# A change to a kernel

A Trainium2 kernel in raw Bass. Each change is traced through the code before it is run; then its result is given, and at the end why.

## The inputs

From the reference program:

~~~python
D_MODEL = 1024
BATCH = 1
SEQ = 1024
DEPTH = 1
DEC_BATCH = 1
DEC_SEQ = 32
PAST_LEN = 1024
CHUNK = 64
D_MIX = D_MODEL
RET_HEADS = 4
RET_DK = 128
RET_DV = 128
HG_HEADS = 4
HG_DK = 128
HG_DV = 128
RET_QK = RET_HEADS * RET_DK
RET_W = RET_HEADS * RET_DV
HG_QK = HG_HEADS * HG_DK
HG_W = HG_HEADS * HG_DV
IN_SIZES = (RET_QK, RET_QK, RET_W, RET_W, HG_QK, HG_QK, HG_W, HG_W)
D_IN = RET_QK * 2 + RET_W * 2 + HG_QK * 2 + HG_W * 2
N_GROUPS = 4
EXP_PER_GROUP = 4
N_EXPERTS = N_GROUPS * EXP_PER_GROUP
TOP_K = 2
D_EXPERT = 512
ROPE_BASE = 10000.0
EPS = 1e-6
kernel_name = "hymba_retention_hgrn2_hmoe_stream_step"
_drawn_inputs = setup_inputs
def setup_inputs(seed: int = 0) -> dict:
    key = jax.random.key(seed)
    ks = jax.random.split(key, 24)
    f32 = jnp.float32
    D = D_MODEL
    n = lambda k, shape, s: jax.random.normal(k, shape, f32) * s
    return {
        'x_prompt': n(ks[0], (BATCH, SEQ, D), 1.0),
        'x_sample': n(ks[1], (DEC_BATCH, DEC_SEQ, D), 1.0),
        'c_prompt': n(ks[2], (BATCH, D), 1.0),
        'c_sample': n(ks[3], (DEC_BATCH, D), 1.0),
        'state_ret': n(ks[4], (DEPTH, DEC_BATCH, RET_HEADS, RET_DK, RET_DV), 1.0),
        'state_hgrn': n(ks[5], (DEPTH, DEC_BATCH, HG_HEADS, HG_DK, HG_DV), 1.0),
        'W_ada': n(ks[6], (DEPTH, D, 6 * D), 0.5 * D ** -0.5),
        'b_ada': n(ks[7], (DEPTH, 6 * D), 0.02),
        'norm1_g': 1.0 + n(ks[8], (DEPTH, D), 0.02),
        'norm2_g': 1.0 + n(ks[9], (DEPTH, D), 0.02),
        'W_in': n(ks[10], (DEPTH, D, D_IN), D ** -0.5),
        'ret_norm_g': 1.0 + n(ks[11], (DEPTH, RET_W), 0.02),
        'hgrn_norm_g': 1.0 + n(ks[12], (DEPTH, HG_W), 0.02),
        'hgrn_lb_logits': n(ks[13], (DEPTH + 1, HG_QK), 0.5),
        'W_out': n(ks[14], (DEPTH, D_MIX, D), D_MIX ** -0.5),
        'W_router_group': n(ks[15], (DEPTH, D, N_GROUPS), D ** -0.5),
        'b_router_group': n(ks[16], (DEPTH, N_GROUPS), 0.01),
        'W_router_expert': n(ks[17], (DEPTH, D, N_EXPERTS), D ** -0.5),
        'b_router_expert': n(ks[18], (DEPTH, N_EXPERTS), 0.01),
        'W_gate_e': n(ks[19], (DEPTH, N_EXPERTS, D, D_EXPERT), D ** -0.5),
        'W_up_e': n(ks[20], (DEPTH, N_EXPERTS, D, D_EXPERT), D ** -0.5),
        'W_down_e': n(ks[21], (DEPTH, N_EXPERTS, D_EXPERT, D), D_EXPERT ** -0.5),
        'final_norm_g': 1.0 + n(ks[22], (D,), 0.02),
    }
def setup_inputs(seed=0):
    import zlib
    import numpy as np
    out = dict(_drawn_inputs(seed))
    spreads = {}
    factors = {'norm1_g': 2.866,
     'norm2_g': 5.837,
     'ret_norm_g': 8.0,
     'hgrn_norm_g': 8.0,
     'b_router_group': 8.0,
     'b_router_expert': 27.949,
     'final_norm_g': 7.836}
    for name, (base, spread) in spreads.items():
        noise = np.random.default_rng([zlib.crc32(name.encode()), seed]).standard_normal(out[name].shape)
        drawn = base * np.exp(spread * noise) if base else spread * noise
        out[name] = __import__('jax').numpy.asarray(drawn.astype(out[name].dtype))
    for name, factor in factors.items():
        out[name] = (out[name] * factor).astype(out[name].dtype)
    return out
~~~

## The kernel

This version passes the check below. Parts that the changes do not touch are left out, as marked.

~~~python
from contextlib import ExitStack
import numpy as np
import concourse.bass as bass
from concourse import mybir
F32 = mybir.dt.float32
F32R = mybir.dt.float32r
I32 = mybir.dt.int32
ALU = mybir.AluOpType
ACT = mybir.ActivationFunctionType
AX = mybir.AxisListType.X
P = 128
D = 1024
KD = D // P
# ... lines 14 to 16 left out
NTOK = SEQ + DEC
NP_T = SEQ // P
NT = NP_T + 1
# ... lines 20 to 22 left out
N_GROUPS = 4
PER_GROUP = 4
NE = N_GROUPS * PER_GROUP
F = 512
# ... lines 27 to 32 stand in the diff
W_OUT_AT = (4, 5, 0, 1, 2, 3, 4, 5)
UNIT_AT = (2560, 1536, 3584, 2048, 0, 512, 1024, 3072)
SLOTS = 2 * NTOK
ROWS = SLOTS + NT * P
PIECE = NTOK // 3
SCALE = float(np.float32(128.0) ** np.float32(-0.5))
LEVELS = (64, 32, 16, 8, 4, 2, 1)
SMALL = 5
# ... lines 41 to 47 stand in the diff
CONSTS = {**KEPT, **TABLES, **LATE}
N_KEPT, N_TABLES = sum(KEPT.values()), sum(TABLES.values())
AT = {name: at for part in (KEPT, TABLES, LATE) for name, at in zip(part, np.cumsum([0, *part.values()]).tolist())}
def width(i):
    return P if i < NP_T else DEC
def constants():
    f = np.float32
    c = {}
    c["ident"] = np.eye(P)
# ... lines 57 to 67 left out
    c["q_decay"] = np.broadcast_to(np.exp((j[None, None] + 1.0) * lg[None, :, None]), (P, HEADS, P))
    full, short = np.exp((P - 1.0 - j)[:, None] * lg), np.exp(np.maximum(DEC - 1.0 - j, 0)[:, None] * lg)
    c["k_decay"] = np.stack([full, short], -1) * SCALE
    c["s_decay"] = np.broadcast_to(np.stack([np.exp(P * lg), np.exp(DEC * lg)], -1), (P, HEADS, 2))
    m, l = np.arange(P)[:, None] % 32, np.arange(32)[None, :]
    masks = [(m // (2 * h) == l // (2 * h)) & (m % (2 * h) < h) & (l % (2 * h) >= h) for h in LEVELS[2:]]
    c["level_mask"] = np.stack([*masks, m == l], 1)
    m, l = np.arange(P)[:, None], np.arange(P)[None, :]
    c["own_block"] = m // 32 == l // 32
# ... lines 77 to 82 stand in the diff
    return np.concatenate([np.asarray(c[k], f).reshape(P, -1) for k in CONSTS], 1)
class Shared:
    def const(self, name, a=0, b=None):
        b = CONSTS[name] if b is None else b
        return (self.consts if name in KEPT else self.tables)[:, AT[name] + a:AT[name] + b]
def allocate(nc, ctx, phase):
    def sb(name, shape, dt=F32):
        return ctx.enter_context(nc.sbuf_tensor(f"{phase}_{name}", shape, dt))
    def ps(name, shape):
        return ctx.enter_context(nc.psum_tensor(f"{phase}_{name}", shape, F32))
    def sem(name):
        return ctx.enter_context(nc.semaphore(f"{phase}_{name}"))
    return sb, ps, sem
def carry(e, idle):
    e.sem_inc(idle, 1)
def f32(ap):
    return ap.bitcast(F32)
def phase_condition(nc, s):
    with ExitStack() as ctx:
        sb, ps, sem = allocate(nc, ctx, "condition")
        XB = 4
# ... lines 104 to 119 left out
        x_in = [sem(f"x_in{n}") for n in range(XB)]
        w_in = [sem(f"w_in{n}") for n in range(2)]
        c_silu, cols_t, cols_done = sem("c_silu"), sem("cols_t"), sem("cols_done")
        root_done, xn_done, xt_done = sem("root_done"), sem("xn_done"), sem("xt_done")
        xlow, xhigh = sem("xlow_copied"), sem("xhigh_copied")
        ada_done, ada_copied, mod_t, gain_done = sem("ada_done"), sem("ada_copied"), sem("mod_t"), sem("gain_done")
        h_done, hi_done, lo_done = sem("h_done"), sem("hi_done"), sem("lo_done")
# ... lines 127 to 130 left out
        ident = s.const("ident")
# ... lines 132 to 134 left out
        def _(sp):
            def x_tile(i):
                if i >= XB:
                    sp.wait_ge(xt_done, i - XB + 1)
                src = a["x_prompt"][0, i * P:(i + 1) * P, :] if i < NP_T else a["x_sample"][0]
                sp.dma_start(xt[0:width(i), i % XB, :], src).then_inc(x_in[i % XB], 16)
# ... lines 141 to 149 left out
            sp.dma_start(ident, a["consts"][:, AT["ident"]:AT["ident"] + P]).then_inc(const_in, 16)
            split = [(0, 8, a["c_prompt"][0]), (8, 16, a["c_sample"][0]), (16, 32, a["b_ada"][0, 0:2 * D]),
# ... lines 152 to 154 left out
            for lo, hi, src in split:
                sp.dma_start(rows[lo:hi, :], src.rearrange("(k p) -> k p", p=P)).then_inc(rows_in, 16)
# ... lines 157 to 173 left out
        def _(act):
            def copy_low(i):
                w = width(i)
                act.wait_ge(xt_done, i + 1)
                act.activation(h32[:, 0:4, i * P:i * P + w], ps_x[2 * (i % 2)][:, :, 0:w], ACT.Copy).then_inc(xlow, 1)
            def shifted(k, step):
                act.activation(h32[:, k, 0:SEQ], h32[:, k, 0:SEQ], ACT.Identity, scale=gain[:, k, 0:1],
                               bias=mod_col[:, k, 0:1]).then_inc(hi_done, 1)
                act.wait_ge(hi_done, step)
            def high(k):
                act.activation(s.h_hi[:, k, 0:SEQ], h32[:, k, 0:SEQ], ACT.Copy).then_inc(hi_done, 1)
            def high_parts(g):
# ... lines 186 to 189 left out
                act.activation(s.h_hi[:, k:k + 4, SEQ:NTOK], s.h_sample[:, k:k + 4, :], ACT.Copy).then_inc(hi_done, 1)
# ... lines 191 to 202 left out
            for i in range(NT):
                w = width(i)
                act.wait_ge(x_in[i % XB], 16 * (i // XB + 1))
# ... lines 206 to 224 left out
        def _(pe):
# ... lines 226 to 234 left out
            def turn_x(i):
# ... lines 236 to 243 left out
                last.then_inc(xt_done, 1)
# ... lines 245 to 265 left out
            pe.transpose(ps_mod[:, 0:56], rows[:, :], ident[0:56, 0:56]).then_inc(cols_t, 1)
# ... lines 267 to 281 left out
        def _(dve):
# ... lines 283 to 373 left out
def phase_mixers(nc, s):
    R = HEADS
    with ExitStack() as ctx:
        sb, ps, sem = allocate(nc, ctx, "mixers")
        raw = s.raw.rearrange("p u (k n) -> p u k n", k=KD)
        w_hi = sb("w_hi", [P, KD, 4, P], F32R)
# ... lines 380 to 400 left out
        turned = sb("turned", [P, 3, P])
# ... lines 402 to 419 left out
        ps_o = ps("ps_o", [P, 4, P])
# ... lines 421 to 423 left out
        wide, ps_cum, ps_a = ps_lv[:, 256:384], ps_lv[:, 384:512], ps_tr[:, 3, :]
        lv = ps_lv[:, 0:(SMALL + 1) * 32].rearrange("p (s l) -> p s l", l=32)
        raw_in = [sem(f"raw_in{n}") for n in range(4)]
        hi_done, lo_done, t_done, t_read = sem("hi_done"), sem("lo_done"), sem("t_done"), sem("t_read")
# ... lines 428 to 452 left out
        ident = s.const("ident")
# ... lines 454 to 462 left out
        def _(sp):
# ... lines 464 to 509 left out
            def late_stores(g):
                val = lambda v: v if isinstance(v, int) else sp.snap(v)
                head, after, added = val(g * 1), val(g * 9 + (9 + PRIMED)), val(g * 1 + (1 + PRIMED))
# ... lines 513 to 548 left out
        def _(pool):
# ... lines 550 to 576 left out
        def _(act):
            def split(u, raws, before):
                act.wait_ge(raw_in[u % 4], raws + 16 * (u // 4 + 1))
                if before is not None:
                    act.wait_ge(*before)
                act.activation(high_of(u), raw[:, u % 4], ACT.Copy).then_inc(hi_done, 1)
# ... lines 583 to 738 left out
        def _(pe):
# ... lines 740 to 935 left out
        def _(dve):
            def split(u, units):
                dve.wait_ge(hi_done, units + (u + 1))
                dve.tensor_tensor(low_of(u), raw[:, u % 4], f32(high_of(u)), ALU.subtract).then_inc(lo_done, 1)
# ... lines 940 to 942 left out
            with dve.Fori(0, R) as g:
# ... lines 944 to 957 left out
                def queries(i):
# ... lines 959 to 963 left out
                    lo = 0 if w == P else 2
                    dve.tensor_tensor(q_in[:, b, 0:w], decay[:, 8, 0:w], q, ALU.mult)
                    dve.tensor_tensor(q_lv[:, lo:7, 0:w], decay[:, 1 + lo:8, 0:w],
                                      q.unsqueeze(1).broadcast_to([P, 7 - lo, w]), ALU.mult).then_inc(ql_done, 1)
# ... lines 968 to 983 left out
                def state(i):
# ... lines 985 to 997 left out
                    dve.scalar_tensor_tensor(out=st[:, 1, :], in0=st[:, 1, :], scalar=last_f[:, i % 2:i % 2 + 1],
                                             in1=ps_s[:, 1, :], op0=ALU.mult, op1=ALU.add).then_inc(s_done, 1)
                def gated(i):
# ... lines 1001 to 1017 left out
                def scored(i):
# ... lines 1019 to 1029 left out
                    if w < P:
                        dve.tensor_reduce(a_hg[0:w, b, 0:w], levels, AX, ALU.add).then_inc(ah_done, 1)
                    else:
                        dve.tensor_reduce(a_dg[:, b, :], levels, AX, ALU.add).then_inc(summed, 1)
# ... lines 1034 to 1042 left out
                def rotary(i):
# ... lines 1044 to 1054 left out
                    pair = lambda t, half: t[0:w].rearrange("p (c a) d -> p c a d", a=2)[:, :, half, :]
# ... lines 1056 to 1091 left out
def phase_output(nc, s):
    with ExitStack() as ctx:
        sb, ps, sem = allocate(nc, ctx, "output")
        raw = s.raw
        w_rest = sb("w_hi", [P, KD - (CHUNKS - RAW), D], F32R)
        w_hi = [(s.w_in_more[:, k] if k < CHUNKS - RAW else w_rest[:, k - (CHUNKS - RAW)]) for k in range(KD)]
# ... lines 1098 to 1112 left out
        ps_o = [ps(f"ps_o{b}", [P, 2, 512]) for b in range(2)]
        ps_t = ps("ps_t", [P, KD, P])
        ps_l = ps("ps_l", [P, 512])
        ps_r = ps("ps_r", [P, 512])
        raw_in = [sem(f"raw_in{n}") for n in range(2)]
        o_in, x_in = [sem(f"o_in{n}") for n in range(2)], [sem(f"x_in{n}") for n in range(2)]
        rows_in, route_in = sem("rows_in"), sem("route_in")
        hi_done, lo_done, ohi_done, olo_done = sem("hi_done"), sem("lo_done"), sem("ohi_done"), sem("olo_done")
        gain_done, mm_done, gated, added, h_stored = (sem("gain_done"), sem("mm_done"), sem("gated"), sem("added"),
                                                      sem("h_stored"))
        root_done, rstd_step, scaled, h2_done = (sem("root_done"), sem("rstd_step"), sem("scaled"),
                                                 sem("h2_done"))
# ... lines 1125 to 1135 stand in the diff
        one_g = sb("one_group", [P, 3, 4])
        one_e = sb("one_expert", [P, 2, 3, 4])
        col = sb("col", [P, 3])
        group_w = sb("group_w", [P, 3])
        top = sb("top", [P, 2, 3])
        by_expert = sb("by_expert", [P, 3, NE])
        chosen = sb("chosen", [P, 2, NT, NE])
        both = sb("both", [P, NT, NE])
# ... lines 1144 to 1156 stand in the diff
        extra = sb("extra", [P, NE])
        tiles = sb("tiles", [P, NE + 1])
        slot_f = sb("slot_f", [P, 2, NT])
        block = ctx.enter_context(nc.Block(no_gpsimd_drain=True))
# ... lines 1161 to 1166 stand in the diff
                w = width(i)
                if i >= 2:
                    sp.wait_ge(olo_done, i - 1)
                src = s.o_scr.rearrange("(k p) t -> p k t", p=P)[:, :, i * P:i * P + w]
                sp.dma_start(o_raw[:, i % 2, :, 0:w], src).then_inc(o_in[i % 2], 16)
            def x_tile(i):
# ... lines 1173 to 1175 left out
                sp.dma_start(x_old[0:width(i), i % 2, :], src).then_inc(x_in[i % 2], 16)
# ... lines 1177 to 1184 left out
            sp.dma_start(mod[0][:, 0:1], mod_row(0)[:, 0:1].broadcast_to([P, 1, D])).then_inc(x_in[0], 16)
            o_tile(2)
            sp.dma_start(mod[0][:, 1:3], mod_row(0)[:, 1:3].broadcast_to([P, 2, D])).then_inc(rows_in, 16)
            sp.dma_start(gain[:, :], a["norm2_g"].broadcast_to([P, D])).then_inc(rows_in, 16)
            x_tile(1)
            sp.wait_ge(lo_done, KD)
            sp.dma_start(mod[1][0:DEC], mod_row(1).broadcast_to([DEC, 3, D])).then_inc(rows_in, 16)
# ... lines 1192 to 1195 left out
            sp.dma_start(b_route[:, 0:4], a["b_router_group"].broadcast_to([P, 4])).then_inc(route_in, 16)
            sp.dma_start(b_route[:, 4:20], a["b_router_expert"].broadcast_to([P, NE])).then_inc(route_in, 16)
            sp.wait_ge(cleared, 1)
            sp.dma_start(s.list_scr.rearrange("(p n) o -> p (n o)", p=P), no_token[:, :]).then_inc(list_clear, 16)
            for i in range(NT):
# ... lines 1201 to 1206 left out
                sp.dma_start(s.h_scr[i * P:i * P + w, :], h2[0:w, i % 2, :]).then_inc(h_stored, 16)
# ... lines 1208 to 1213 left out
            sp.wait_ge(mm_done, 2 * NT)
            for c in range(RAW, CHUNKS):
                load_chunk(sp, s, 0, c, s.more[:, c - RAW], prefetched)
            sp.dma_start(s.x_scr, x_dec[:, :]).then_inc(h_stored, 16)
            sp.wait_ge(h_stored, 16 * NT + 16)
            sp.wait_ge(prefetched, 32 * CHUNKS)
        @block.gpsimd
        def _(pool):
            pool.memset(no_token[:, :], 0).then_inc(cleared, 1)
# ... lines 1223 to 1235 stand in the diff
            def o_high(i):
                w = width(i)
                act.wait_ge(o_in[i % 2], 16 * (i // 2 + 1))
                if i >= 2:
                    act.wait_ge(mm_done, 2 * (i - 1))
                act.activation(o_hi[:, i % 2, :, 0:w], o_raw[:, i % 2, :, 0:w], ACT.Copy).then_inc(ohi_done, 1)
            def turned(i):
# ... lines 1243 to 1247 left out
            def exponentials(group):
                lo, hi = GROUPS[group]
                for n in range(2):
                    act.wait_ge(less_max, 2 * group + n + 1)
                    act.activation(probs[:, n, 0:hi - lo], probs[:, n, 0:hi - lo], ACT.Exp).then_inc(exp_done, 1)
            for k in range(KD):
                if k >= 6:
                    act.wait_ge(raw_in[k - 6], 16)
                act.activation(w_hi[k], raw[:, W_OUT_AT[k]], ACT.Copy).then_inc(hi_done, 1)
                if k == 1:
                    o_high(0)
            for i in range(NT):
# ... lines 1260 to 1273 left out
                act.activation(rstd[0:w, i:i + 1], rstd[0:w, i:i + 1], ACT.Exp, scale=-0.5).then_inc(root_done, 1)
                for group, (_, end) in enumerate(GROUPS[:-1]):
                    if i == end:
# ... lines 1277 to 1282 stand in the diff
                w = width(i)
                pe.wait_ge(h2_done, i + 1)
                pe.wait_ge(t_read, i)
                for k in range(KD):
                    last = pe.transpose(ps_t[:, k, 0:w], h2[0:w, i % 2, k * P:(k + 1) * P], ident[0:w, 0:w])
                last.then_inc(t_done, 1)
            def score(i):
                w = width(i)
                pe.wait_ge(t_read, i + 1)
                pe.wait_ge(l_read, i)
# ... lines 1293 to 1296 left out
            def count(group):
                pe.wait_ge(both_done, group + 1)
                pe.wait_ge(slots_done, group + 1)
# ... lines 1300 to 1303 left out
                last.then_inc(counted, 1)
            for i in range(NT):
                w, b = width(i), i % 2
                pe.wait_ge(olo_done, i + 1)
                if i >= 2:
                    pe.wait_ge(gated, i - 1)
                order = [(c, k) for c in range(2) for k in range(KD)] if i else [(c, k) for k in range(KD) for c in range(2)]
                for c, k in order:
# ... lines 1312 to 1315 left out
                        hi, lo = o_hi[:, b, k, 0:w], o_lo[:, b, k, 0:w]
# ... lines 1317 to 1324 left out
                        if k == KD - 1:
                            last.then_inc(mm_done, 1)
# ... lines 1327 to 1329 left out
                    score(i - 1)
                for group, (_, end) in enumerate(GROUPS[:-1]):
                    if i == end + 1 == NT - 1:
# ... lines 1333 to 1342 stand in the diff
                w = width(i)
                dve.wait_ge(ohi_done, i + 1)
                dve.tensor_tensor(o_lo[:, i % 2, :, 0:w], o_raw[:, i % 2, :, 0:w], f32(o_hi[:, i % 2, :, 0:w]),
                                  ALU.subtract).then_inc(olo_done, 1)
            steps = [0]
            def then(ins):
                steps[0] += 1
                ins.then_inc(route, 1)
                dve.wait_ge(route, steps[0])
            def wide(t, n=4):
                return t.unsqueeze(2).broadcast_to([*t.shape, n])
# ... lines 1354 to 1361 left out
            def softmax(group, N, n, src):
                p, c = probs[:, n, 0:N], col[:, 0:N]
                then(dve.tensor_reduce(c, src, AX, ALU.max))
                dve.tensor_tensor(p, src, wide(c), ALU.subtract).then_inc(less_max, 1)
# ... lines 1366 to 1369 left out
            def add_bias(i):
                w = width(i)
                dve.wait_ge(l_done, i + 1)
                dve.tensor_tensor(logits[0:w, i, :], ps_l[0:w, 0:20], b_route[0:w, :], ALU.add).then_inc(l_read, 1)
            def choose(group):
                lo, hi = GROUPS[group]
                N, T = hi - lo, slice(lo, hi)
                dve.wait_ge(l_read, hi)
# ... lines 1378 to 1387 left out
                then(dve.scalar_tensor_tensor(out=p, in0=one_e[:, 0, 0:N], scalar=-2.0, in1=p,
                                              op0=ALU.mult, op1=ALU.add))
                pick(N, one_e[:, 1, 0:N], top[:, 1, 0:N], p)
                for c in range(2):
                    last = dve.tensor_tensor(view(chosen[:, c, T]), of_group,
                                             one_e[:, c, 0:N].unsqueeze(2).broadcast_to([P, N, 4, 4]), ALU.mult)
                then(last)
                if hi == NT:
                    for a_, b_ in ((DEC, 2 * DEC), (2 * DEC, P)):
# ... lines 1397 to 1402 stand in the diff
                        then(last)
                last.then_inc(both_done, 1)
                c = col[:, 0:N]
                then(dve.tensor_tensor(c, top[:, 0, 0:N], top[:, 1, 0:N], ALU.add))
                then(dve.reciprocal(c, c))
                then(dve.tensor_tensor(c, c, group_w[:, 0:N], ALU.mult))
                then(dve.tensor_tensor(s.weight[:, :, T], top[:, :, 0:N], c.unsqueeze(1).broadcast_to([P, 2, N]),
                                       ALU.mult))
            def enter(group):
                lo, hi = GROUPS[group]
                N, T = hi - lo, slice(lo, hi)
                def of_chosen(out, table):
# ... lines 1415 to 1428 stand in the diff
                row, b = NE * COLS, beyond[:, :, 0:N]
                then(dve.scalar_tensor_tensor(out=p1, in0=r, scalar=float(row), in1=p0, op0=ALU.mult, op1=ALU.add))
                dve.tensor_scalar(b, n_p, 1.0, float((REST - P) * row), ALU.min, ALU.mult)
                then(dve.scalar_tensor_tensor(out=p0, in0=n_p, scalar=float(1 - REST * row), in1=p1,
                                              op0=ALU.mult, op1=ALU.add))
                dve.tensor_tensor(entry[:, :, T], p0, b, ALU.add).then_inc(slots_done, 1)
            then(dve.memset(logits[:, :, :], 0.0))
            for t in (both, before, rank_of, chosen[:, 0], chosen[:, 1]):
                then(dve.memset(t[:, :, :], 0.0))
            dve.tensor_copy(token[:, :], s.const("token")).then_inc(slots_done, 1)
            for k in range(KD):
                dve.wait_ge(hi_done, k + 1)
                dve.tensor_tensor(w_lo[:, k], raw[:, W_OUT_AT[k]], f32(w_hi[k]), ALU.subtract).then_inc(lo_done, 1)
# ... lines 1442 to 1444 left out
            def norm_rows(q, rows):
                dve.wait_ge(rows_in, 48)
                dve.scalar_tensor_tensor(out=mod[q][0:rows, 2], in0=mod[q][0:rows, 2], scalar=1.0,
                                         in1=gain[0:rows, :], op0=ALU.add, op1=ALU.mult).then_inc(gain_done, 1)
                dve.wait_ge(gain_done, q + 1)
            for i in range(NT):
# ... lines 1451 to 1455 left out
                if i == 0:
                    dve.wait_ge(x_in[0], arrived)
                dve.wait_ge(mm_done, 2 * i + 2)
                dve.tensor_tensor(x_new, ps_o[b][0:w].rearrange("p c d -> p (c d)"), mod[q][0:w, 0],
                                  ALU.mult).then_inc(gated, 1)
                dve.wait_ge(gated, i + 1)
                dve.wait_ge(x_in[b], arrived)
                dve.tensor_tensor(x_new, x_new, x_old[0:w, b, :], ALU.add).then_inc(added, 1)
# ... lines 1464 to 1470 left out
                if i >= 2:
                    dve.wait_ge(t_done, i - 1)
                    dve.wait_ge(h_stored, 16 * (i - 1))
                dve.wait_ge(root_done, 3 * i + 3)
                seed = rstd[0:w, i:i + 1]
                dve.scalar_tensor_tensor(out=newton[0:w], in0=mean_sq[0:w, i:i + 1], scalar=s.eps[0:w, :], in1=seed,
                                         op0=ALU.add, op1=ALU.mult).then_inc(rstd_step, 1)
# ... lines 1478 to 1486 left out
                dve.tensor_tensor(h2[0:w, b, :], h2[0:w, b, :], mod[q][0:w, 1], ALU.add).then_inc(h2_done, 1)
# ... lines 1488 to 1491 left out
                for group, (_, end) in enumerate(GROUPS[:-1]):
                    if i == end + 1 == NT - 1:
                        enter(group)
                for group, (_, end) in enumerate(GROUPS[:-1]):
                    if i == end:
                        choose(group)
            add_bias(NT - 1)
# ... lines 1499 to 1505 stand in the diff
            then(dve.tensor_tensor(over[:, :, :], n_of[:, :].unsqueeze(2).broadcast_to([P, NE, COLS - 1]),
                                   s.const("limits").unsqueeze(1).broadcast_to([P, NE, COLS - 1]), ALU.is_gt))
            then(dve.tensor_reduce(extra[:, :], over[:, :, :], AX, ALU.add))
            then(dve.memset(tiles[:, 0:1], 0.0))
            then(dve.tensor_tensor_scan(tiles[:, 1:NE + 1], ones[:, 0:NE], extra[:, :], 0.0, ALU.mult, ALU.add))
# ... lines 1511 to 1531 stand in the diff
        h_hi = sb("h_hi", [P, KF, P], F32R)
        h_lo = sb("h_lo", [P, KF, P], F32R)
        y = sb("y", [P, D])
# ... lines 1535 to 1540 left out
        ps_h = ps("ps_h", [P, 4, P])
        ps_y = ps("ps_y", [P, 2, 512])
        ps_r = ps("ps_rest", [P, 512])
        lists = sb("lists", [P, NE * COLS], I32)
# ... lines 1545 to 1551 stand in the diff
                                                    sem("rest_stored"))
        block = ctx.enter_context(nc.Block(no_gpsimd_drain=True))
        a = s.args
        ident = s.const("ident")
        def val(e, v):
            return v if isinstance(v, int) else e.snap(v)
        def plan(e, at, most):
            at = slice(at, at + 1) if isinstance(at, int) else bass.ds(at, 1)
            return e.value_load(s.plan[0:1, at], min_val=0, max_val=most)
        def rests(e, x):
            return plan(e, val(e, x + 32), COLS - 1), plan(e, val(e, x + 65), 2 * NTOK // REST)
        def experts(e, tile):
            with e.Fori(0, NE - 1) as x:
                tile(x)
# ... lines 1566 to 1574 stand in the diff
                    if c % 2 == 0:
                        split = sp.snap(x * PAIRS + (c // 2 + 1 - PAIRS))
                        turned = sp.snap(before * 4 + (PRIMED - 2 if c < 8 else PRIMED))
                        sp.wait_ge(lo_done, split)
                        carry(sp, idle)
                        sp.wait_ge(rest_pe, turned)
                        carry(sp, idle)
                    load_chunk(sp, s, sp.snap(x * 1), c, raw[c], raw_in[c // 2])
            turned = sp.snap(plan(sp, 64 + NE, 2 * NTOK // REST) * 4 + PRIMED)
            sp.wait_ge(lo_done, NE * PAIRS)
            sp.wait_ge(rest_pe, turned)
            carry(sp, idle)
            sp.dma_start(raw[2 * EARLY], s.mod_scr[0:1, 3 * D:4 * D].broadcast_to([P, D])).then_inc(raw_in[EARLY], 16)
            sp.dma_start(raw[2 * EARLY + 1], a["final_norm_g"].unsqueeze(0).broadcast_to([P, D])).then_inc(raw_in[EARLY], 16)
        @block.gpsimd
        def _(pool):
            for semaphore in (y_done, hid_done, rest_pe, rest_act):
                pool.sem_inc(semaphore, PRIMED)
            pool.wait_ge(lists_in, 16)
            def gather(column, rows, n):
                pool.tensor_copy(index[0:rows, :], lists[0:rows, column]).then_inc(index_done, 1)
                pool.wait_ge(index_done, n)
                if not isinstance(n, int):
                    carry(pool, idle)
                pool.indirect_dma_start(out=x_rows[0:rows, :], out_offset=None, in_=s.h_scr[:, :],
                                        in_offset=bass.IndirectOffsetOnAxis(ap=index[0:rows, 0:1], axis=0))\
                    .then_inc(x_in, 16)
            def gather_rests(x, first):
                m = plan(pool, val(pool, x + 32), COLS - 1)
                before = plan(pool, val(pool, x + 64), 2 * NTOK // REST)
                with pool.If(m > 0):
                    with pool.Fori(0, m) as j:
                        pool.wait_ge(xt_done, 1 if first else val(pool, x))
# ... lines 1608 to 1615 stand in the diff
                    return
                after = pool.snap(x + 1)
                gather_rests(after, False)
                turned = plan(pool, pool.snap(x + 66), 2 * NTOK // REST)
# ... lines 1620 to 1626 stand in the diff
            pool.wait_ge(rest_stored, all_rests)
            carry(pool, idle)
            pool.wait_ge(y_stored, 16 * (NE + 1))
            for i in range(EARLY):
                w = width(i)
                for c in range(2):
                    pool.indirect_dma_start(out=raw[2 * i + c][0:w, :], out_offset=None, in_=s.y_scr[0:SLOTS, :],
                                            in_offset=bass.IndirectOffsetOnAxis(ap=s.slot[0:w, c, i:i + 1], axis=0))\
                        .then_inc(s.row_sets[SET_OF[i]], 16)
        @block.scalar
        def _(act):
            def split(x, p):
                if isinstance(x, int):
                    act.wait_ge(raw_in[p], 64)
                else:
                    act.wait_ge(raw_in[p], act.snap(x * 64 + 64))
                    act.wait_ge(used, act.snap(x * CH + (2 * p + 2 - CH)))
                act.activation(w_hi[:, 2 * p:2 * p + 2], raw_pair[p], ACT.Copy).then_inc(hi_done, 1)
            def x_high(x):
                act.wait_ge(xt_done, val(act, x + 1))
                for n in range(2):
                    act.activation(x_hi[:, 4 * n:4 * n + 4, :], ps_x[n][:, :, :], ACT.Copy).then_inc(xhi_done, 1)
# ... lines 1649 to 1651 left out
            def rest_in(r):
                rest_step(r, 1)
                act.activation(rest_x.rearrange("p k t -> p (k t)"),
                               ps_x[0].rearrange("p k t -> p (k t)")[:, 0:KD * REST], ACT.Copy).then_inc(rest_act, 1)
# ... lines 1656 to 1658 left out
            def rest_turned(r):
                rest_step(r, 3)
                act.activation(rest_h[:, :], ps_x[1][:, 0, :], ACT.Copy).then_inc(rest_act, 1)
            def rest_out(x, r, j):
                first = plan(act, x, 2 * NTOK)
# ... lines 1664 to 1667 left out
                act.activation(rest_y[:, :], ps_r[:, 256:512], ACT.Copy).then_inc(rest_act, 1)
# ... lines 1669 to 1682 left out
            def tile(x):
                last = isinstance(x, int)
                after = None if last else act.snap(x + 1)
                def pair(p):
                    if not last:
                        split(after, p)
                def silu(n):
                    act.wait_ge(used, val(act, x * CH + 4 * (n + 1)))
# ... lines 1691 to 1714 left out
                if not last:
                    x_high(after)
                pair(4)
                start = plan(act, x, 2 * NTOK)
                row = act.snap(start, min_val=0, max_val=SLOTS)
                act.wait_ge(used, val(act, x * CH + CH))
                act.wait_ge(y_stored, val(act, x * 16 + 16))
                act.activation(y[:, :], ps_y.rearrange("p m n -> p (m n)"), ACT.Copy).then_inc(y_done, 1)
                pair(5)
                act.wait_ge(y_done, val(act, x + (1 + PRIMED)))
# ... lines 1725 to 1742 stand in the diff
        def _(dve):
            def split(x, p):
                dve.wait_ge(hi_done, val(dve, x * PAIRS + (p + 1)))
                dve.tensor_tensor(w_lo[:, 2 * p:2 * p + 2], raw_pair[p], f32(w_hi[:, 2 * p:2 * p + 2]),
                                  ALU.subtract).then_inc(lo_done, 1)
            def x_low(x):
                for n in range(2):
                    dve.wait_ge(xhi_done, val(dve, x * 2 + (n + 1)))
                    last = dve.tensor_tensor(x_lo[:, 4 * n:4 * n + 4, :], ps_x[n][:, :, :],
                                             f32(x_hi[:, 4 * n:4 * n + 4, :]), ALU.subtract)
                last.then_inc(xlo_done, 1)
            def rest_product(x):
                m = plan(dve, val(dve, x + 32), COLS - 1)
                before = plan(dve, val(dve, x + 64), 2 * NTOK // REST)
                with dve.If(m > 0):
                    with dve.Fori(0, m) as j:
                        dve.wait_ge(rest_act, dve.snap((before + j) * 4 + (PRIMED + 2)))
# ... lines 1760 to 1762 left out
            def tile(x):
                last = isinstance(x, int)
                after = None if last else dve.snap(x + 1)
                def pair(p):
# ... lines 1767 to 1778 left out
                pair(1)
                product(1)
                pair(2)
                if not last:
                    rest_product(after)
                h_low(1)
                if not last:
                    x_low(after)
# ... lines 1787 to 1795 stand in the diff
                split(0, p)
            experts(dve, tile)
        @block.tensor
        def _(pe):
            def turn_x(arrived, x):
                pe.wait_ge(x_in, arrived)
                if not isinstance(x, int):
                    pe.wait_ge(xlo_done, x)
                for k in range(KD):
                    last = pe.transpose(ps_x[k // 4][:, k % 4, :], x_rows[:, k * P:(k + 1) * P], ident)
                last.then_inc(xt_done, 1)
            def rest_in(x, r):
                pe.wait_ge(x_in, pe.snap(r * 16 + 16) if isinstance(x, int) else pe.snap((r + x) * 16))
# ... lines 1809 to 1826 left out
            def rest_turn(r):
                pe.wait_ge(rest_dve, r)
                carry(pe, idle)
                pe.transpose(ps_x[1][:, 0, :], rest_hid[:, :], ident).then_inc(rest_pe, 1)
# ... lines 1831 to 1853 left out
            with pe.If(m > 0):
                pe.wait_ge(xlo_done, 1)
                rest_in(0, pe.snap(none + 1))
            rest_front(0, m, none)
            def tile(x):
# ... lines 1859 to 1861 left out
                after = None if last_expert else pe.snap(x + 1)
# ... lines 1863 to 1867 left out
                pe.wait_ge(xlo_done, val(pe, x + 1))
# ... lines 1869 to 1914 left out
def phase_combine(nc, s):
    with ExitStack() as ctx:
        sb, ps, sem = allocate(nc, ctx, "combine")
# ... lines 1918 to 1931 left out
        ident = s.const("ident")
# ... lines 1933 to 1940 left out
        def _(sp):
            sp.dma_start(gate_s[:, :], s.mod_scr[1:2, 3 * D:4 * D].broadcast_to([DEC, D])).then_inc(rows_in, 16)
# ... lines 1943 to 1950 left out
        def _(pool):
# ... lines 1952 to 1959 left out
        def _(act):
            for i in range(DIRECT):
                wait_rows(act, i)
                act.activation(part[:, i], y(i, 0), ACT.Copy, scale=s.weight[:, 0, i:i + 1]).then_inc(first_done, 1)
# ... lines 1964 to 1980 left out
        def _(pe):
# ... lines 1982 to 1993 left out
        def _(dve):
# ... lines 1995 to 2002 left out
            for i in range(NT):
# ... lines 2004 to 2007 left out
                if i < DIRECT:
                    dve.wait_ge(first_done, 1 + i * (NT - DIRECT + 1))
                    dve.scalar_tensor_tensor(out=total, in0=y(i, 1), scalar=s.weight[0:w, 1, i:i + 1], in1=total,
                                             op0=ALU.mult, op1=ALU.add).then_inc(added, 1)
                    dve.wait_ge(added, STEPS * i + 1)
                else:
                    dve.wait_ge(mixed, i - DIRECT + 1)
                    dve.sem_inc(added, 1)
# ... lines 2016 to 2018 left out
                dve.tensor_tensor(x_at(i), x_at(i), part[0:w, b], ALU.add).then_inc(added, 1)
# ... lines 2020 to 2022 left out
def build(nc, args, outs):
    s = Shared()
    s.args, s.outs = args, outs
    with ExitStack() as ctx:
        sb, ps, sem = allocate(nc, ctx, "all")
# ... lines 2028 to 2031 left out
        s.h_scr = nc.dram_tensor("h_scratch", [NTOK, D], F32).ap()
        s.list_scr = nc.dram_tensor("list_scratch", [P * NE * COLS, 1], I32).ap()
        s.x_scr = nc.dram_tensor("x_scratch", [DEC, D], F32).ap()
        s.y_scr = nc.dram_tensor("y_scratch", [ROWS, D], F32).ap()
        s.slot = sb("slot", [P, 2, NT], I32)
        s.weight = sb("weight", [P, 2, NT])
        s.plan = sb("plan", [1, 96], I32)
        s.raw = sb("raw", [P, RAW, D])
        with ExitStack() as ctx2:
            sb2, ps2, _ = allocate(nc, ctx2, "early")
# ... lines 2042 to 2047 left out
            s.h_sample = sb2("h_sample", [P, KD, DEC])
            s.w0_hi = sb2("w0_hi", [P, KD, P], F32R)
            s.w0_lo = sb2("w0_lo", [P, KD, P], F32R)
            s.ps_p = [ps2(f"ps_proj{n}", [P, 512]) for n in range(2)]
            s.ps_d = ps2("ps_d", [P, 4, P])
            phase_condition(nc, s)
            phase_mixers(nc, s)
        s.x_mid = sb("x_mid", [P, NP_T, D])
# ... lines 2056 to 2061 stand in the diff
        s.slots = [part(c, 1)[:, 0] for c in range(CHUNKS)]
        s.slot_pairs = [part(c, 2) for c in range(0, CHUNKS, 2)]
        s.slot_in = [sem(f"slot_in{n}") for n in range(CHUNKS // 2)]
        s.row_sets = [sem(f"row_set{n}") for n in range(SET_OF[-1] + 1)]
# ... lines 2066 to 2087 left out
~~~

## The check

Each version is built for the chip and then run in the instruction-level simulator with its race detector on. The run must end, and the outputs must be finite and agree with the reference within bounds. A version can fail by a data race, a semaphore race, a deadlock, NaN or inf, wrong values, a read of memory that it has not written, or a refusal by the build. The simulator fills memory that was never written with NaN and refuses most reads of bytes that still belong to an earlier tile.

## Change 1, to the kernel above

~~~diff
--- before.py
+++ after.py
@@ -27,6 +27,7 @@
 KF = F // P
 CHUNKS = 12
 RAW = 6
+READY = 5
 EARLY = 0
 SET_OF = (0, 1, 2, 3, 3, 3, 4, 4, 4)
 GROUPS = ((0, 2), (2, 4), (4, 7), (7, NT))
@@ -41,7 +42,7 @@
 REST = DEC
 COLS = 1 + (NTOK - P) // REST
 PRIMED = 4
-KEPT = dict(ident=P, ones=P, tri=P, iota=NE, limits=COLS - 1, place=NE, token=NT)
+KEPT = dict(ident=P, ones=P, tri=P, places=P, iota=NE, limits=COLS - 1, place=NE, token=NT)
 TABLES = dict(cos=NT * 64, sin=NT * 64, ret_decay=HEADS * P, q_decay=HEADS * P, level_mask=(SMALL + 1) * 32, own_block=P,
               k_decay=2 * HEADS, s_decay=2 * HEADS)
 LATE = dict(steps=(len(LEVELS) + 2) * P)
@@ -77,6 +78,7 @@
     between = lambda ref: ((m > ref) & (m <= l)) | ((m > l) & (m <= ref))
     c["steps"] = np.stack([m > l, *(between(l // (2 * h) * (2 * h) + h - 1) for h in LEVELS), m <= l], 1)
     c["iota"] = np.broadcast_to(np.arange(NE), (P, NE))
+    c["places"] = np.broadcast_to(np.arange(P), (P, P))
     c["place"] = np.broadcast_to(np.arange(NE) * COLS, (P, NE))
     c["token"] = np.arange(NT)[None, :] * P + np.arange(P)[:, None]
     c["limits"] = np.broadcast_to(P + REST * np.arange(COLS - 1.0), (P, COLS - 1))
@@ -1125,11 +1127,10 @@
         t_done, t_read, l_done, l_read = sem("t_done"), sem("t_read"), sem("l_done"), sem("l_read")
         cleared, list_clear = sem("cleared"), sem("list_clear")
         route, exp_done, both_done, counted = sem("route"), sem("exp_done"), sem("both_done"), sem("counted")
-        less_max, slots_done, scattered, prefetched = (sem("less_max"), sem("slots_done"), sem("scattered"),
-                                                       sem("prefetched"))
+        less_max, slots_done, prefetched = sem("less_max"), sem("slots_done"), sem("prefetched")
         no_token = sb("no_token", [P, NE * COLS], I32)
         x_dec = sb("x_dec", [DEC, D])
-        token = sb("token", [P, NT], I32)
+        token, entry = s.token, s.entry
         logits = sb("logits", [P, NT, N_GROUPS + NE])
         probs = sb("probs", [P, 2, 3, 4])
         eq4 = sb("eq4", [P, 3, 4])
@@ -1144,13 +1145,14 @@
         before = sb("before", [P, NT + 1, NE])
         rank_of = sb("rank_of", [P, NT, NE])
         prod = sb("prod", [P, 2, 3, NE])
-        rank = sb("rank", [P, 2, 3])
+        rank = sb("rank", [P, 2, NT])
         past = sb("past", [P, 2, 3, COLS - 1])
         n_past = sb("n_past", [P, 2, 3])
         beyond = sb("beyond", [P, 2, 3])
         place = sb("place", [P, 2, 2, 3])
-        entry = sb("entry", [P, 2, NT], I32)
-        all_prod = sb("all_prod", [P, NT, NE])
+        all_prod = sb("all_prod", [P, 2 * NT, NE])
+        at_place = sb("at_place", [P, NT, P])
+        id_first = sb("id_first", [P, NT])
         n_of = sb("n_of", [P, NE])
         first = sb("first", [P, NE + 1])
         over = sb("over", [P, NE, COLS - 1])
@@ -1161,6 +1163,7 @@
         a = s.args
         ident = s.const("ident")
         x_at = lambda i: s.x_mid[:, i, :] if i < NP_T else x_dec[:, :]
+        n_tokens, first_list = ps_o[1][:, 0, 0:NE], ps_o[1][:, 1, 0:1]
         @block.sync
         def _(sp):
             def o_tile(i):
@@ -1223,13 +1226,18 @@
             pool.wait_ge(list_clear, 16)
             for n, (lo, hi) in enumerate(GROUPS):
                 pool.wait_ge(slots_done, n + 2)
+                if hi == NT:
+                    pool.wait_ge(h_stored, 16 * NT + 16)
+                    pool.indirect_dma_start(out=s.x_rows[:, :], out_offset=None, in_=s.h_scr[:, :],
+                                            in_offset=bass.IndirectOffsetOnAxis(ap=s.index[:, 0:1], axis=0))\
+                        .then_inc(s.x_in, 16)
+                    pool.wait_ge(slots_done, n + 3)
                 for i in range(lo, hi):
                     w = width(i)
                     for c in range(2):
                         at = bass.IndirectOffsetOnAxis(ap=entry[0:w, c, i:i + 1], axis=0)
                         pool.indirect_dma_start(out=s.list_scr[:, :], out_offset=at, in_=token[0:w, i:i + 1],
-                                                in_offset=None).then_inc(scattered, 16)
-            pool.wait_ge(scattered, 16 * 2 * NT)
+                                                in_offset=None).then_inc(s.scattered, 16)
         @block.scalar
         def _(act):
             act.preload_act_table_set("natural_log_exp_and_others")
@@ -1277,6 +1285,12 @@
                         exponentials(group)
             turned(NT - 1)
             exponentials(len(GROUPS) - 1)
+            act.preload_act_table_set("silu_and_others")
+            act.wait_ge(mm_done, 2 * NT)
+            act.wait_ge(prefetched, 32 * CHUNKS)
+            for p in range(READY):
+                pair = raw[:, 2 * p:2 * p + 2] if 2 * p < RAW else s.more[:, 2 * p - RAW:2 * p - RAW + 2]
+                act.activation(s.w_hi[:, 2 * p:2 * p + 2], pair, ACT.Copy)
         @block.tensor
         def _(pe):
             def to_logits(i):
@@ -1333,10 +1347,18 @@
                         count(group)
             to_logits(NT - 1)
             score(NT - 1)
+            def list_first(lo, hi):
+                for i in range(lo, hi):
+                    last = pe.matmul(first_list, at_place[:, i, :], id_first[:, i:i + 1], start=(i == 0), stop=(i == NT - 1))
+                return last
+            begun = GROUPS[-1][0]
+            pe.wait_ge(gated, NT)
+            pe.wait_ge(slots_done, len(GROUPS))
+            list_first(0, begun)
             count(len(GROUPS) - 1)
-            pe.wait_ge(l_read, NT)
-            pe.matmul(ps_l[:, 0:NE], s.const("ones"), before[:, NT, :], start=True, stop=True)\
-              .then_inc(counted, 1)
+            pe.matmul(n_tokens, s.const("ones"), before[:, NT, :], start=True, stop=True).then_inc(counted, 1)
+            pe.wait_ge(both_done, len(GROUPS) + 1)
+            list_first(begun, NT).then_inc(counted, 1)
         @block.vector
         def _(dve):
             def o_low(i):
@@ -1397,6 +1419,7 @@
                         last = dve.memset(chosen[a_:b_, :, NT - 1, :], 0.0)
                     then(last)
                 then(dve.tensor_tensor(both[:, T], chosen[:, 0, T], chosen[:, 1, T], ALU.add))
+                dve.tensor_tensor(id_first[:, T], both[:, T, 0], s.const("token", lo, hi), ALU.mult)
                 for i in range(lo, hi):
                     last = dve.tensor_tensor(before[:, i + 1, :], before[:, i, :], both[:, i, :], ALU.add)
                     if i + 1 < hi:
@@ -1415,14 +1438,21 @@
                     for c in range(2):
                         last = dve.tensor_tensor(prod[:, c, 0:N], chosen[:, c, T], table, ALU.mult)
                     then(last)
-                    then(dve.tensor_reduce(out[:, :, 0:N], prod[:, :, 0:N], AX, ALU.add))
-                of_chosen(place[:, 0], s.const("place").unsqueeze(1).broadcast_to([P, N, NE]))
+                    then(dve.tensor_reduce(out, prod[:, :, 0:N], AX, ALU.add))
+                of_chosen(place[:, 0, :, 0:N], s.const("place").unsqueeze(1).broadcast_to([P, N, NE]))
                 dve.wait_ge(counted, group + 1)
                 then(dve.tensor_copy(rank_of[:, T, :], ps_r[:, lo * NE:hi * NE].rearrange("p (t e) -> p t e", e=NE)))
-                of_chosen(rank, rank_of[:, T])
-                r, n_p, p0, p1 = rank[:, :, 0:N], n_past[:, :, 0:N], place[:, 0, :, 0:N], place[:, 1, :, 0:N]
+                one = dve.tensor_tensor(at_place[:, T, :], s.const("places").unsqueeze(1).broadcast_to([P, N, P]),
+                                        rank_of[:, T, 0:1].broadcast_to([P, N, P]), ALU.is_equal)
+                if hi == NT:
+                    one.then_inc(both_done, 1)
+                of_chosen(rank[:, :, T], rank_of[:, T])
+                if hi == NT:
+                    dve.wait_ge(counted, len(GROUPS) + 2)
+                    dve.tensor_copy(s.index[:, :], first_list).then_inc(slots_done, 1)
+                r, n_p, p0, p1 = rank[:, :, T], n_past[:, :, 0:N], place[:, 0, :, 0:N], place[:, 1, :, 0:N]
                 for c in range(2):
-                    last = dve.tensor_tensor(past[:, c, 0:N], wide(rank[:, c, 0:N], COLS - 1),
+                    last = dve.tensor_tensor(past[:, c, 0:N], wide(rank[:, c, T], COLS - 1),
                                              s.const("limits").unsqueeze(1).broadcast_to([P, N, COLS - 1]), ALU.is_ge)
                 then(last)
                 then(dve.tensor_reduce(n_p, past[:, :, 0:N], AX, ALU.add))
@@ -1499,7 +1529,7 @@
             choose(len(GROUPS) - 1)
             enter(len(GROUPS) - 1)
             dve.wait_ge(counted, len(GROUPS) + 1)
-            then(dve.tensor_copy(n_of[:, :], ps_l[:, 0:NE]))
+            then(dve.tensor_copy(n_of[:, :], n_tokens))
             ones = s.const("ones")
             then(dve.memset(first[:, 0:1], 0.0))
             then(dve.tensor_tensor_scan(first[:, 1:NE + 1], ones[:, 0:NE], n_of[:, :], 0.0, ALU.mult, ALU.add))
@@ -1511,21 +1541,20 @@
             then(dve.tensor_copy(s.plan[:, 0:NE + 1], first[0:1, :]))
             then(dve.tensor_copy(s.plan[:, 32:32 + NE], extra[0:1, :]))
             then(dve.tensor_copy(s.plan[:, 64:64 + NE + 1], tiles[0:1, :]))
-            then(dve.tensor_tensor(both[:, :, :], rank_of[:, :, :], first[:, 0:NE].unsqueeze(1).broadcast_to([P, NT, NE]),
-                                   ALU.add))
-            for c in range(2):
-                then(dve.tensor_tensor(all_prod[:, :, :], both[:, :, :], chosen[:, c], ALU.mult))
-                then(dve.tensor_reduce(slot_f[:, c, :], all_prod[:, :, :], AX, ALU.add))
-            dve.tensor_copy(s.slot[:, :, :], slot_f[:, :, :])
+            then(dve.tensor_tensor(all_prod[:, :, :], chosen.rearrange("p c t e -> p (c t) e"),
+                                   first[:, 0:NE].unsqueeze(1).broadcast_to([P, 2 * NT, NE]), ALU.mult))
+            then(dve.tensor_reduce(slot_f.rearrange("p c t -> p (c t)"), all_prod[:, :, :], AX, ALU.add))
+            dve.tensor_tensor(s.slot[:, :, :], slot_f[:, :, :], rank[:, :, :], ALU.add)
 def phase_experts(nc, s):
     CH = CHUNKS
     with ExitStack() as ctx:
         sb, ps, sem = allocate(nc, ctx, "experts")
         PAIRS = CH // 2
         raw, raw_pair, raw_in = s.slots, s.slot_pairs, s.slot_in
-        w_hi = sb("w_hi", [P, CH, D], F32R)
+        w_hi, x_rows = s.w_hi, s.x_rows
+        sb("memory_of_w_hi", [P, CH, D], F32R)
+        sb("memory_of_x_rows", [P, D])
         w_lo = sb("w_lo", [P, CH, D], F32R)
-        x_rows = sb("x_rows", [P, D])
         x_hi = sb("x_hi", [P, KD, P], F32R)
         x_lo = sb("x_lo", [P, KD, P], F32R)
         hid = sb("hid", [P, 2, 256])
@@ -1545,7 +1574,7 @@
         index = sb("index", [P, 1], I32)
         lists_in, index_done = sem("lists_in"), sem("index_done")
         hi_done, lo_done, used = sem("hi_done"), sem("lo_done"), sem("used")
-        x_in, xt_done, xhi_done, xlo_done = sem("x_in"), sem("xt_done"), sem("xhi_done"), sem("xlo_done")
+        x_in, xt_done, xhi_done, xlo_done = s.x_in, sem("xt_done"), sem("xhi_done"), sem("xlo_done")
         act_done, hid_done, ht_done = sem("act_done"), sem("hid_done"), sem("ht_done")
         y_done, y_stored, idle = sem("y_done"), sem("y_stored"), sem("idle")
         rest_pe, rest_act, rest_dve, rest_stored = (sem("rest_pe"), sem("rest_act"), sem("rest_dve"),
@@ -1566,9 +1595,10 @@
             tile(NE - 1)
         @block.sync
         def _(sp):
-            sp.dma_start(lists[:, :], s.list_scr.rearrange("(p n) o -> p (n o)", p=P)).then_inc(lists_in, 16)
             for n in range(CH // 2):
                 sp.sem_inc(raw_in[n], 64)
+            sp.wait_ge(s.scattered, 16 * 2 * NT)
+            sp.dma_start(lists[:, :], s.list_scr.rearrange("(p n) o -> p (n o)", p=P)).then_inc(lists_in, 16)
             with sp.Fori(1, NE) as x:
                 before = plan(sp, sp.snap(x + 64), 2 * NTOK // REST)
                 for c in range(CH):
@@ -1608,8 +1638,7 @@
                         pool.wait_ge(rest_pe, pool.snap((before + j) * 4 + (PRIMED - 3)))
                         carry(pool, idle)
                         gather(bass.ds(pool.snap(j + x * COLS + 1), 1), REST,
-                               pool.snap(before + j + (2 if first else x + 1)))
-            gather(slice(0, 1), P, 1)
+                               pool.snap(before + j + (1 if first else x)))
             gather_rests(0, True)
             def tile(x):
                 if isinstance(x, int):
@@ -1620,7 +1649,7 @@
                 pool.wait_ge(xt_done, after)
                 pool.wait_ge(rest_pe, pool.snap(turned * 4 + (PRIMED - 3)))
                 carry(pool, idle)
-                gather(bass.ds(pool.snap(after * COLS), 1), P, pool.snap(turned + after + 1))
+                gather(bass.ds(pool.snap(after * COLS), 1), P, pool.snap(turned + after))
             experts(pool, tile)
             total = plan(pool, 64 + NE, 2 * NTOK // REST)
             all_rests = pool.snap(total * 16 + 16)
@@ -1725,18 +1754,16 @@
                 act.wait_ge(rest_stored, act.snap(end * 16 + 16))
                 carry(act, idle)
                 act.dma_start(s.y_scr[bass.ds(row, P), :], y[:, :]).then_inc(y_stored, 16)
-            act.preload_act_table_set("silu_and_others")
+            act.sem_inc(hi_done, READY)
             act.sem_inc(rest_stored, 16)
             act.dma_start(s.y_scr[SLOTS:SLOTS + P, 0:P], ident).then_inc(y_stored, 16)
-            for p in range(3):
-                split(0, p)
             x_high(0)
             m = plan(act, 32, COLS - 1)
             none = act.snap(m * 0)
             with act.If(m > 0):
                 rest_in(act.snap(none + 1))
             rest_front(0, m, none)
-            for p in range(3, PAIRS):
+            for p in range(READY, PAIRS):
                 split(0, p)
             experts(act, tile)
         @block.vector
@@ -1787,9 +1814,9 @@
                 pair(3)
                 pair(4)
                 pair(5)
-            for p in range(2):
-                split(0, p)
+            split(0, 0)
             x_low(0)
+            split(0, 1)
             split(0, 2)
             rest_product(0)
             for p in range(3, PAIRS):
@@ -2056,6 +2083,13 @@
         with nc.sbuf_tensor("output_w_hi_in_more", [P, CHUNKS - RAW, D], F32R) as s.w_in_more:
             pass
         s.more = sb("raw_more", [P, CHUNKS - RAW, D])
+        s.token, s.entry = sb("token_of", [P, NT], I32), sb("entry", [P, 2, NT], I32)
+        s.index = sb("first_index", [P, 1], I32)
+        s.x_in, s.scattered = sem("x_in"), sem("scattered")
+        with ExitStack() as ctx2:
+            sb2, _, _ = allocate(nc, ctx2, "first")
+            s.w_hi = sb2("w_hi", [P, CHUNKS, D], F32R)
+            s.x_rows = sb2("x_rows", [P, D])
         phase_output(nc, s)
         more = s.more
         part = lambda c, n: s.raw[:, c:c + n] if c < RAW else more[:, c - RAW:c - RAW + n]
~~~

### Trace

1. Hunks in order.
- READY=5; KEPT gains `places` (128 columns, 512 B per partition) and `constants` fills it.
- Output phase: `scattered`, `token` and `entry` become shared. `rank` widens to [P,2,NT] and `all_prod` to [P,2*NT,NE]; `at_place` and `id_first` are new.
- `n_tokens` and `first_list` are views of the two banks of `ps_o[1]`.
- Pool: the first gather moves into the output phase (`s.index`, `s.x_rows`, `s.x_in`), and the final scatter wait is dropped.
- ACT: silu preload plus five copies into `s.w_hi`.
- PE: `list_first` matmuls; the `l_read` wait is dropped.
- DVE: `id_first`, `at_place`, the index copy, and a new slot formula.
- Experts: `w_hi` and `x_rows` come from `s`, with placeholder tensors; SP waits `s.scattered`; index counts drop by one; `hi_done` is pre-incremented; DVE split order changes.
- Build: new shared tensors, and `w_hi`/`x_rows` opened and closed before `phase_output`.

2. Constants. `AT` is a cumulative sum per part, and `const` adds offsets inside the part, so inserting `places` shifts names consistently. Most of the loads from `a["consts"]` are left out; the visible one uses `AT["ident"]`. `s.const("token", lo, hi)` gives [P,N], matching `both[:, T, 0]`.

3. `slots_done`. DVE increments: token copy 1, groups 0 to 2 give 2, 3, 4, index copy 5, last entry 6. Pool waits n+2: 2, 3, 4, then 5 before the gather, then n+3 = 6 before the last scatters. PE waits `len(GROUPS)` = 4 before `list_first(0, 7)`. Only DVE increments, in order, so each threshold has one meaning.

4. `both_done` and `counted`. Four choices raise `both_done` to 4; `at_place` of group 3 makes 5, which PE awaits before `list_first(7, 9)`. `counted`: 4 after group 3, 5 with `n_tokens`, 6 with the list. Does DVE waiting for 6 inside `enter(3)` close a cycle? PE needs `gated` 9, `slots_done` 4 and `both_done` 4, then 5. DVE issues `at_place` after `counted` 4 and before waiting for 6. No cycle.

5. Are `at_place` and `id_first` complete when PE reads them? For groups 0 to 2, `slots_done` 4 comes from a later DVE instruction, behind several `then` waits. For group 3, `id_first` precedes `at_place`, whose own completion raises `both_done`. The Trainium skill's ScalarE page on PSUM ("PSUM — Partial Sum Buffer") says the VectorE queue is strict FIFO. `rank_of` is waited on through `then` before `at_place` reads it. Closed.

6. PSUM. `ps_o[b]` is [P,2,512] fp32, so two banks of 2 KiB. The last use of `ps_o[1]` as output is tile 7; `pe.wait_ge(gated, NT)` puts the DVE read before the new write. `first_list` opens with start at i=0 and is interleaved with `count(3)` in `ps_r` and `n_tokens` in the other bank. The skill's PSUM page says `first_mm` clears only the bank containing the output, so the open sum keeps its bits. DVE copies `first_list` after `counted` 6, when PE has no later matmul shown. Different banks otherwise; no collision.

7. Values. `matmul(first_list, at_place[:, i, :], id_first[:, i:i+1])` yields, for place p, the sum of token ids with rank p among those chosen for expert 0. Ranks are distinct, unchosen ids are multiplied by zero, and the rows past DEC in tile 8 have `chosen` cleared. Empty places give 0, matching the zero-filled `no_token`. Ids reach at most 1055; each sum has one nonzero term. The int32 copy therefore holds valid rows of `h_scr`.

8. Slots. Old: sum of (rank_of + first)·chosen. New: sum of first·chosen, plus `rank`. `rank` is the sum of rank_of·chosen, now kept for all NT tiles. `of_chosen` takes a full output view, and both callers pass one of [P,2,N]. The final add reads `slot_f` after `then`. Equal values.

9. The overlay. `s.w_hi` takes 48 KiB and `s.x_rows` the next 4 KiB, from where `phase_output` begins allocating. Does ACT overwrite live output tensors? Printed first allocation: `w_rest`, 2·4 KiB. The next allocations are left out. The copies cover 10·4 KiB = 40 KiB, equal to `w_rest` plus a 32 KiB `w_lo`; W_out and o operands are dead after `act.wait_ge(mm_done, 2 * NT)`. Their DVE producers and readers precede those matmuls. The exact order cannot be read, so this place stays open but shows no fault.

10. `x_rows` sits 48 KiB in. Its gather follows `slots_done` 5, after all output matmuls through `counted` 6, and `h_stored` 160, the total of nine h stores and x_dec. Source rows have landed. Bytes belonging to o operands would be dead; the order is again unprinted.

11. The prefetch inputs of the copies: `prefetched` 32·12 is the complete total, so no partial DMA count can satisfy it. The indices 2p < 6 go to `raw`, p=3,4 to `s.more[:, 0:2]` and `[:, 2:4]`. Slices are right. Exp uses finish before the silu preload; the later functions shown are Copy, which the skill's ScalarE page lists as filler in every set.

12. Phase boundary. The copies have no semaphore; `act.sem_inc(hi_done, READY)` comes in the next Block. Could it run ahead of the copies' completion? The `s.plan` and `s.slot` writes at the end of DVE's block are also consumed across this boundary without a semaphore, which requires the block exit to order engine work. `no_gpsimd_drain` touches only Pool, whose pending DMAs carry persistent semaphores: `s.x_in` and `s.scattered`. Their sources `token`, `entry` and `index` are allocated outside both phases, so no reuse while in flight.

13. Experts placeholders come first, 48 KiB then 4 KiB, at the same base after `phase_output` closes, so `w_lo` and the rest lie beyond. SP waits 16·2·9 = 288 on `s.scattered`, all 18 scatters, before reading `list_scr`.

14. Index counts. First rest: before 0, j 0 → 1, with no main copy ahead. After expert 0, the main copy for `after`=1 is number turned+1: all rests so far plus one. For rests of expert x there are x−1 mains and `before` rests ahead, plus j, plus 1 → before+j+x. At 15 the same formula holds. `x_in` totals are unchanged, since the first gather still gives 16.

15. `hi_done`: 5, then p=5 makes 6 = PAIRS; expert 1 waits 64·2 on `raw_in`, still cumulative with the SP increment. ACT now does `x_high(0)` and the rests before split 5, while DVE does splits 0 to 2 before `rest_product(0)` as earlier. `x_low(0)` needs `x_high(0)`, which needs only the transposes. No cycle shows.

16. Space. Output growth is `at_place` 4608 B, `all_prod` 576 B, `places` 512 B and about 100 B more. The full total cannot be formed with the allocations left out; a build refusal is the chief residual risk.

17. Weighing: every printed count, bank and formula agrees. The riskiest new access is the ACT write into `s.w_hi` over output-phase memory, ordered by `act.wait_ge(mm_done, 2 * NT)`; after it come the unprinted layout and space. The forecast is a pass.

Verdict before the run: it passes the check (chance of passing: 75 in 100).

### Result

The version passed the check. It also gave the right result on a Trainium2 chip.

## Why change 1 passed

A near version read memory that it had not written, or went out of bounds:

~~~text
RuntimeError: Attempt to read data for sbuf tensor experts_w_hi (id: 121) accessed memory that's potentially conflicting with
  - first_w_hi (line 92, 
~~~

From that version to this one:

~~~diff
--- before.py
+++ after.py
@@ -1291,5 +1291,5 @@
             for p in range(READY):
                 pair = raw[:, 2 * p:2 * p + 2] if 2 * p < RAW else s.more[:, 2 * p - RAW:2 * p - RAW + 2]
-                act.activation(s.first_hi[:, 2 * p:2 * p + 2], pair, ACT.Copy)
+                act.activation(s.w_hi[:, 2 * p:2 * p + 2], pair, ACT.Copy)
         @block.tensor
         def _(pe):
@@ -1552,6 +1552,7 @@
         PAIRS = CH // 2
         raw, raw_pair, raw_in = s.slots, s.slot_pairs, s.slot_in
-        w_hi = sb("w_hi", [P, CH, D], F32R)
-        x_rows = sb("x_rows", [P, D])
+        w_hi, x_rows = s.w_hi, s.x_rows
+        sb("memory_of_w_hi", [P, CH, D], F32R)
+        sb("memory_of_x_rows", [P, D])
         w_lo = sb("w_lo", [P, CH, D], F32R)
         x_hi = sb("x_hi", [P, KD, P], F32R)
@@ -2088,6 +2089,5 @@
         with ExitStack() as ctx2:
             sb2, _, _ = allocate(nc, ctx2, "first")
-            s.first_hi = sb2("w_hi", [P, 2 * READY, D], F32R)
-            sb2("other_w_hi", [P, CHUNKS - 2 * READY, D])
+            s.w_hi = sb2("w_hi", [P, CHUNKS, D], F32R)
             s.x_rows = sb2("x_rows", [P, D])
         phase_output(nc, s)
~~~

The fragile point is the handoff of `s.w_hi`. ACT writes its first ten chunks in the output phase with `act.activation(s.w_hi[:, 2 * p:2 * p + 2], pair, ACT.Copy)`, and the experts phase reads them later without copying again.

The near version wrote those bytes as `s.first_hi` (tensor `first_w_hi`) and read them through a second tensor made by `w_hi = sb("w_hi", [P, CH, D], F32R)`. The simulator refused that read: `experts_w_hi` "accessed memory that's potentially conflicting with" `first_w_hi`. The message decides the rule: a read through one tensor of bytes last written through another counts as a read of foreign data, even at the same address.

The passing version uses `w_hi, x_rows = s.w_hi, s.x_rows`, so writer and reader share one handle. `sb("memory_of_w_hi", ...)` and `sb("memory_of_x_rows", ...)` only reserve the 48 KiB and 4 KiB, so that `w_lo` and later tensors do not land on them.

Within the output phase, `act.wait_ge(mm_done, 2 * NT)` holds the copies until the output matmuls have finished, and `act.wait_ge(prefetched, 32 * CHUNKS)` until their sources have landed. What happens without the reservations or these waits was not run.

The trace in hindsight. The forecast was right. Steps 9 and 13 decided it, by the matmul wait and the reserved base, but step 13 treated the placeholders only as layout. It never tested whether writer and reader used the same tensor, which is what the near version broke.

Step 5 has one false source: "ScalarE page on PSUM" is the PSUM page; its FIFO statement is real.

The other counts recompute: 288 on `s.scattered`, 160 on `h_stored`, `counted` 6, `slots_done` 6, 40 KiB of copies.

Step 9 guessed a 32 KiB `w_lo` second in an unprinted layout, step 10 left its order open, and step 12 inferred ordering at the block exit. The pass settles the space doubt of step 16 and shows no fault from the overlay in that run.

To carry over. When a buffer is filled in one phase and read in a later one over reused memory, check that both go through the same tensor handle and that the later phase reserves its bytes; most reads under one name of bytes written under another are refused by this simulator, even at equal addresses.
